# A change to a kernel

A Trainium2 kernel in Tile for eight cores. Each change is traced through the code before it is run; then its result is given, and at the end why.

## The inputs

From the reference program:

~~~python
D_MODEL = 1024
BATCH = 1
SEQ = 256
DEPTH = 2
SSM_WIDTH = 512
SSM_GROUP = 16
SSM_GROUPS = SSM_WIDTH // SSM_GROUP
SSM_STATE = 64
DT_MIN = 1e-3
DT_MAX = 1e-1
HEAD_DIM = 128
N_HEADS = D_MODEL // HEAD_DIM
N_KV_HEADS = 2
ATTN_WIDTH = N_HEADS * HEAD_DIM
KV_WIDTH = N_KV_HEADS * HEAD_DIM
IDX_HEADS = 8
IDX_DIM = 64
IDX_SCALE = (IDX_HEADS * IDX_DIM) ** -0.5
TOPK_MAX = 256
Q_BLOCK = 128
ROPE_THETA = 10000.0
D_FF = -(-8 * D_MODEL // (3 * 256)) * 256
DEEPNORM_ALPHA = (2 * DEPTH) ** 0.25
DEEPNORM_BETA = (8 * DEPTH) ** -0.25
LN_EPS = 1e-5
IN_SIZES = (SSM_WIDTH, ATTN_WIDTH, KV_WIDTH, KV_WIDTH, IDX_HEADS * IDX_DIM, IDX_DIM, IDX_HEADS, D_MODEL, D_MODEL)
IN_OFFSETS = [int(o) for o in np.cumsum(IN_SIZES)[:-1]]
D_IN = int(sum(IN_SIZES))
kernel_name = 'hybrid_s5_dsa_deepnorm_block'
~~~

The reference program's inputs, by name, type and shape, before any split over the cores:

~~~text
x: bfloat16 [1, 256, 1024]
c: bfloat16 [1, 1024]
w_cond: bfloat16 [2, 1024, 6144]
b_cond: bfloat16 [2, 6144]
w_in: bfloat16 [2, 1024, 4680]
ssm_lam_re: bfloat16 [2, 32, 64]
ssm_lam_im: bfloat16 [2, 32, 64]
ssm_log_dt: bfloat16 [2, 32]
ssm_b_re: bfloat16 [2, 32, 64, 16]
ssm_b_im: bfloat16 [2, 32, 64, 16]
ssm_c_re: bfloat16 [2, 32, 16, 64]
ssm_c_im: bfloat16 [2, 32, 16, 64]
ssm_d: bfloat16 [2, 512]
ssm_w_glu: bfloat16 [2, 512, 512]
ssm_b_glu: bfloat16 [2, 512]
p_ssm: bfloat16 [2, 512, 1024]
p_attn: bfloat16 [2, 1024, 1024]
w_out: bfloat16 [2, 1024, 1024]
ln1_g: bfloat16 [2, 1024]
ln1_b: bfloat16 [2, 1024]
w_gate_up: bfloat16 [2, 1024, 5632]
w_down: bfloat16 [2, 2816, 1024]
ln2_g: bfloat16 [2, 1024]
ln2_b: bfloat16 [2, 1024]
~~~

## The kernel

This version passes the check below. Parts that the changes do not touch are left out, as marked.

~~~python
import math
import numpy as np
import ml_dtypes
import concourse.bass as bass
from concourse import mybir
BF = ml_dtypes.bfloat16
bf16 = mybir.dt.bfloat16
f32 = mybir.dt.float32
OP = mybir.AluOpType
AF = mybir.ActivationFunctionType
A8 = ("core_a", "core_b", "hbm")
D, T, L = 1024, 256, 2
ALPHA = (2 * L) ** 0.25
# ... lines 14 to 19 left out
CH = [118, 117, 117]
# ... lines 21 to 42 left out
def _tables():
# ... lines 44 to 64 left out
    t["rotm"] = R.T.copy()
    r = rot(64)
    for p in range(2):
        m1 = np.zeros((128, 128))
        m2 = np.zeros((128, 128))
        m1[0:64, 64 * p : 64 * p + 64] = np.eye(64)
        m1[64:128, 64 * p : 64 * p + 64] = r.T
        m2[0:64, 64 * p : 64 * p + 64] = r
        m2[64:128, 64 * p : 64 * p + 64] = np.eye(64)
        t[f"s1_{p}"] = m1.T.copy()
        t[f"s2_{p}"] = m2.T.copy()
    t["bi4"] = np.tile(np.eye(32), (4, 4))
    sel = np.zeros((128, 4, 2, 32))
    dsel = np.zeros((128, 4, 2, 16))
    for g in range(4):
        for j in range(16):
# ... lines 81 to 90 stand in the diff
        self._tc, self._engine = tc, engine
    def __getattr__(self, name):
        call = getattr(self._engine, name)
        def run(*args, **kwargs):
            out = self._tc.keep_in_program_order(call(*args, **kwargs))
            self.__dict__["last"] = out.ins
            return out
        return run
def kernel(tc, ins, outs):
    nc = tc.nc
    pid = nc.partition_id()
    V, S, PE, SP, G = (InOrder(tc, e) for e in (nc.vector, nc.scalar, nc.tensor, nc.sync, nc.gpsimd))
    tb = _tables()
    cb = np.concatenate([tb[k] for k in BF_ORDER], 1).astype(BF)
    boff, o = {}, 0
    for k in BF_ORDER:
# ... lines 107 to 114 left out
    misc[:, 42] = np.where(ri == 0, 1.0, -1.0)
    misc[:, 43] = np.arange(128) % 32 < 16
    misc[:, 44] = np.arange(128) % 32 >= 16
    cf = np.concatenate([tb[k] for k in F_ORDER] + [misc], 1).astype(np.float32)
    qp, kp = np.arange(T)[:, None], np.arange(T)[None]
    cm = np.where(kp <= qp, 0.0, NEG).reshape(8, 1, 32, T)
    cm = np.tile(cm, (1, 4, 1, 1)).reshape(8 * 128, T).astype(BF)
    own = np.stack([tb["qidxc"], tb["qidxs"], tb["cosm"], tb["sinm"]], 1)
    own = own.reshape(128, 4, 8, 32).transpose(2, 0, 1, 3).reshape(8 * 128, 128).astype(np.float32)
    turns = []
    for r in range(8):
        h = slice(128 * (r // 4), 128 * (r // 4) + 128)
        k = r % 4 < 2
        turns.append(np.concatenate([tb["cosm"][:, h] if k else np.ones((128, 128)), tb["sinm"][:, h] * float(k)], 1))
    turns = np.concatenate(turns, 0).astype(np.float32)
    d_cb = nc.inline_tensor(cb, name="d_cb")
    d_id = nc.inline_tensor(np.eye(128).astype(BF), name="d_id")
    d_cf = nc.inline_tensor(cf, name="d_cf")
    d_cm = nc.inline_tensor(cm, name="d_cm")
    d_turn = nc.inline_tensor(turns, name="d_turn")
    d_own = nc.inline_tensor(own, name="d_own")
    with tc.sbuf_pool(name="k", bufs=1) as K, tc.sbuf_pool(name="w", bufs=1) as W, tc.sbuf_pool(
        name="w2", bufs=2
    ) as W2, tc.psum_pool(name="ps", bufs=7) as PS, tc.psum_pool(name="pw", bufs=1) as PW:
        def psum(name, dt=f32, n=512):
            return PS.tile([128, n], dt, name=name, tag="ps")
        def kt(shape, dt, name, tag=None):
            return K.tile(shape, dt, name=name, tag=tag or name)
        DOUBLE = ("fac0", "fac1", "fac2", "fth", "u", "uo", "st", "fap")
        def wt(shape, dt, name, tag=None):
            return (W2 if name in DOUBLE else W).tile(shape, dt, name=name, tag=tag or name)
        def flat(ap):
            while len(ap.shape) > 2:
                ap = ap.rearrange("p a b ... -> p (a b) ...") if len(ap.shape) > 3 else ap.rearrange("p a b -> p (a b)")
            return ap
        bufs = {}
        def xbuf(name, shape, dt=bf16):
            bufs[name] = kt(shape, dt, "x_" + name)
            return bufs[name]
        whole = {}
        for nm in ("ya", "ys", "yt", "mg", "u2", "act0", "act1", "act2", "un"):
# ... lines 156 to 162 stand in the diff
                for j in range(2):
                    bufs[f"{nm}{l}.{j}"] = whole[nm][:, :, 128 * j : 128 * j + 128]
        xbuf("q0", [128, 8, 32])
        bufs["q1"] = bufs["q0"]
        xbuf("kv0", [128, 8, 128])
        bufs["kv1"] = bufs["kv0"]
        for nm in ("st10", "st20", "st11", "st21"):
            xbuf(nm, [128, 8, 12], f32)
        for j in range(2):
            bufs[f"f{j}"] = whole[("ys", "yt")[j]]
        xbuf("mA", [128, 8, 2], f32)
# ... lines 174 to 176 left out
        wcond, w_in = ins["w_cond"], ins["w_in"]
# ... lines 178 to 182 left out
        S.dma_start(out=vrc[:], in_=ins["c"][0].rearrange("(a b) -> a b", b=128))
        idt = kt([128, 128], bf16, "idt")
        S.dma_start(out=idt[:], in_=d_id[:, :])
# ... lines 186 to 191 left out
        for q, nm in enumerate(("ssm_lam_re", "ssm_lam_im")):
            G.dma_start(out=vr3[8 * q : 8 * q + 8, 0:64], in_=ins[nm].rearrange("l g p -> (l g) p"))
        ldt = kt([128, 8], bf16, "ldt")
        G.dma_start(out=ldt[:], in_=ins["ssm_log_dt"].rearrange("l g -> (l g)").partition_broadcast(128))
        vr2 = kt([128, 128], bf16, "vr2")
        V.memset(vr2[:], 0.0)
        r0 = 8
        G.dma_start(out=vr2[r0 : r0 + 2, 0:64], in_=ins["ssm_d"][:, :])
# ... lines 200 to 205 left out
        r0 = 0
        for nm in ("ln1_g", "ln1_b", "ln2_g", "ln2_b"):
# ... lines 208 to 222 left out
        SP.dma_start(
            out=xo[:], in_=ins["x"][0].rearrange("(j p) c -> p j c", p=128)[:, :, bass.ds(pid * 128, 128)]
# ... lines 225 to 228 left out
        cst = {k: cbt[:, boff[k][0] : boff[k][1]] for k in BF_ORDER}
        cst["ident"] = ident
        cft = kt([128, cf.shape[1]], f32, "cft")
        kidx = cft[:, 0:256]
        misc_t = cft[:, 256:302]
        hsel = misc_t[:, 43:45]
        ntab, ph1, ph2, sgn = misc_t[:, 0:40], misc_t[:, 40:41], misc_t[:, 41:42], misc_t[:, 42:43]
        cmt = kt([128, 256], bf16, "cmt")
        ownt = kt([128, 4, 32], f32, "ownt")
        turnt = kt([128, 2, 128], f32, "turnt")
        def hold_for(t, behind):
            if behind:
                t = t[0:1, 0, 0:1] if len(t.shape) == 3 else t[0:1, 0, 0, 0:1]
                G.memset(t, 0.0)
        def load_idx(l, behind=None):
            return load_idx_a(l, (behind, behind)), load_wss(l, behind)
        def load_idx_a(l, behind):
            a = wt([128, 8, 584], bf16, "widx")
            for h in range(2):
                load_idx_half(l, a, h, behind[h])
            return a
        def load_idx_half(l, a, h, behind):
            hold_for(a[:, 4 * h : 4 * h + 4, :], behind)
            SP.dma_start(out=a[:, 4 * h : 4 * h + 4, :], in_=kview(w_in[l])[:, 4 * h : 4 * h + 4, 2048:2632])
        def load_wss(l, behind=None):
            e = wt([128, 8, 64], bf16, "wss")
            hold_for(e[:], behind)
            SP.dma_start(out=e[:], in_=kview(w_in[l])[:, :, bass.ds(pid * 64, 64)])
            return e
        def load_win(l, behind=None):
            d = wt([128, 8, 128], bf16, "wq")
            hold_for(d[:], behind)
            SP.dma_start(out=d[:], in_=kview(w_in[l])[:, :, bass.ds(pid * 128 + 512, 128)])
            b = wt([128, 8, 128], bf16, "wkv")
            hold_for(b[:], behind)
            SP.dma_start(out=b[:], in_=kview(w_in[l])[:, :, bass.ds((pid & 3) * 128 + 1536, 128)])
            return b, d
        def load_gates(l, behind=None):
            g = wt([128, 8, 2, 128], bf16, "wg")
            hold_for(g[:], behind)
            for i in range(2):
                SP.dma_start(
                    out=g[:, :, i, :], in_=kview(w_in[l])[:, :, bass.ds(pid * 128 + 2632 + 1024 * i, 128)]
# ... lines 272 to 299 stand in the diff
            SP.dma_start(out=pa[:], in_=kview(ins["p_attn"][l]))
            return pa
        def load_wo(l, behind=None):
            wo = wt([128, 8, 128], bf16, "wo")
# ... lines 304 to 313 stand in the diff
            return wt([128, 8, 3, 128], bf16, "wd")
        def load_wd(l, wd, behind=None):
            src = ins["w_down"][l].rearrange("(r x) c -> r x c", r=8)
            hold_for(wd[:], behind)
            SP.dma_start(
                out=wd[0:117].rearrange("p r t c -> p r (t c)"), in_=src[:, 0:351].rearrange("r (p t) c -> p r (t c)", t=3)
            )
            SP.dma_start(out=wd[117:118, :, 0, :], in_=src[:, 351:352].rearrange("r o c -> o r c"))
        def load_wc(blk, behind=None):
            w = wt([128, 8, 256], bf16, f"wc{blk % 3}")
            hold_for(w[:], behind)
            SP.dma_start(out=w[:], in_=kview(wcond[blk // 3])[:, :, bass.ds(pid * 256 + 2048 * (blk % 3), 256)])
            return w
        widx = wt([128, 8, 584], bf16, "widx")
        for h in range(2):
            load_idx_half(0, widx, h, None)
        S.dma_start(out=cft[:], in_=d_cf[:, :])
        for q, nm in enumerate(("ssm_c_re", "ssm_c_im")):
# ... lines 332 to 343 stand in the diff
            shared_outs=[b[:] for b in {id(b): b for n, b in bufs.items() if "." not in n and n not in ("f0", "f1")}.values()]
            + [whole[n][:] for n in HALVED],
            sems=len(bufs),
        ) as cc:
            sem = dict(zip(bufs, cc.sems))
            def exchange(name, dst, src, **pattern):
                with tc.issue_after(G.last):
                    inc = cc.remote_dma_broadcast_einops(dst, src, remote_sem=sem[name], **pattern)
                    cc.wait_inc(sem[name], inc, acquire=[bufs[name][:]])
            def gather(name, src, sub=128):
                exchange(name, bufs[name][0:sub, :, :], src[0:sub], repeat="R p f -> S p R f")
            def gather_half(name, j, src, sub=128):
                gather(f"{name}.{j}", src[:, 128 * j : 128 * j + 128], sub)
            def a2a(name, src):
                exchange(name, bufs[name][:], src, rearrange="R p S f -> S p R f")
            def warm(n, src, p=None):
                p = p or PW.tile([128, 512], f32, name="pwarm", tag="pwarm")
                for _ in range(n):
                    PE.matmul(p[:, 0:256], lhsT=src[:, 0:128], rhs=src[:, 0:256], start=True, stop=True)
# ... lines 363 to 392 left out
            pc0 = psum("pc0")
            cond_cols(wc0, pc0, 0)
            V.tensor_tensor(cnd[:, 0:2], pc0[:, 0:2], v1[:, 8:10], op=OP.add)
            sc0 = kt([128, 1], f32, "sc0")
            V.tensor_scalar(sc0[:], cnd[:, 1:2], 1.0, None, op0=OP.add)
            u0 = wt([128, 256], bf16, "u")
            V.tensor_scalar(u0[:], pxo[:, 0:256], sc0[:], cnd[:, 0:1], op0=OP.mult, op1=OP.add)
            gather("u0", u0[:])
            hold_for(ownt[:], "sent")
            SP.dma_start(out=ownt[:], in_=d_own[bass.ds(pid * 128, 128), :].rearrange("p (a b) -> p a b", a=4))
            SP.dma_start(out=cbt[:], in_=d_cb[:, :])
            SP.dma_start(out=cmt[:], in_=d_cm[bass.ds(pid * 128, 128), :])
            wss = load_wss(0)
            win = load_win(0)
            SP.dma_start(out=turnt[:], in_=d_turn[bass.ds(pid * 128, 128), :].rearrange("p (a b) -> p a b", a=2))
            load_glu(0)
            wg = load_gates(0)
            def cond_mm(blocks):
                p = psum("pcg")
                for i, wc in enumerate(blocks):
                    cond_cols(wc, p, 2 * i)
                return p
            def cond_gather(name, n, p):
                t = kt([128, 2 * n], f32, "t_" + name)
                V.tensor_copy(t[:], p[:, 0 : 2 * n])
                gather(name, t[:])
            def own_mod(name, n, col):
                src = bufs[name][:].rearrange("p r (b t) -> p b r t", t=2)
                m = kt([128, n, 16], f32, "m_" + name)
                for b in range(n):
                    V.tensor_copy(m[:, b, :].rearrange("p (r t) -> p r t", t=2), src[:, b])
                V.tensor_tensor(
                    cnd[:, col : col + 2 * n].unsqueeze(2),
                    m[:].rearrange("p b (h q) -> p (b h) q", h=2)[:, :, bass.ds(pid, 1)],
# ... lines 427 to 458 left out
            mg = kt([128, 8, 40], f32, "mg")
# ... lines 460 to 585 left out
            def scale_wd(wd, row, c):
                sz = CH[c]
                V.tensor_tensor(wd[0:sz, :, c], wd[0:sz, :, c], row[0:sz, :].unsqueeze(1).to_broadcast([sz, 8, 128]), op=OP.mult)
            def mixer(l, uT, widx, win, wg, post, hooks):
                widx, wss = widx
                wkv, wq = win
                def hook(name):
                    if name in hooks:
                        hooks[name]()
                uo = wt([128, 8, 32], bf16, "uo")
# ... lines 596 to 598 left out
                for k in range(8):
                    for e in range(2):
                        PE.matmul(
# ... lines 602 to 606 left out
                            tile_position=(0, 64 * e),
# ... lines 608 to 619 left out
                for j in range(4):
                    for k in range(8):
                        PE.matmul(
# ... lines 623 to 627 left out
                            tile_position=(0, 32 * j),
# ... lines 629 to 656 left out
                    V.tensor_scalar(dp[:, p, :], cst["bi4"], wsc[:, p : p + 1], None, op0=OP.mult)
# ... lines 658 to 671 left out
                for h in range(2):
                    o_ = pwk[64 * h : 64 * h + 64, 0:128]
                    ks = slice(128 * h, 128 * h + 128)
# ... lines 675 to 677 left out
                    for p in range(2):
                        PE.matmul(
# ... lines 680 to 684 left out
                            tile_position=(0, 64 * h),
# ... lines 686 to 702 left out
                for i in range(8):
# ... lines 704 to 708 left out
                    src = work[:] if i else pwk[:, 0:128]
# ... lines 710 to 735 left out
                def shifts():
                    for h in range(2):
                        pu = psum("pu")
                        for gg in range(2):
                            g = 2 * h + gg
                            for e in range(2):
                                for b2 in range(4):
                                    b = 2 * b2 + e
                                    PE.matmul(
# ... lines 745 to 749 left out
                                        tile_position=(0, 32 * b2),
                                    )
                        S.copy(flat(ub[:, 2 * h : 2 * h + 2]), pu[:])
                def turn(name, src, n):
                    p = psum(name)
                    for i, m_ in enumerate(("ident", "rotm")):
                        PE.matmul(p[:, 0:n], lhsT=cst[m_], rhs=flat(src[:, i]), start=i == 0, stop=i == 1)
# ... lines 757 to 759 left out
                hook("kern_a")
                hook("dd")
                pkr = turn("pkr", kcs, 128)
                S.copy(kvs[:], pkr[:, 0:128])
                gather(f"kv{l}", kvs[:])
                hook("kv")
                hook("kern_b")
                qg = bufs[f"q{l}"]
                qrs = wt([128, 2, 8, 32], bf16, "qrs")
                for q in range(2):
                    G.tensor_tensor(
# ... lines 771 to 781 stand in the diff
                        lhsT=dd[:, l, h, :],
                        rhs=zsp[:, 8 + 128 * h : 136 + 128 * h],
                        start=h == 0,
                        stop=False,
                        skip_group_check=True,
                    )
                def taps(a, c0, n, k0, last=False):
                    for g in range(4):
                        PE.matmul(
                            py[32 * g : 32 * g + 32, 128 - n : 128],
                            lhsT=hold["km"][:, g, a, k0 : k0 + 32],
# ... lines 793 to 795 left out
                            tile_position=(0, 32 * g),
# ... lines 797 to 813 left out
                for kv in range(2):
# ... lines 815 to 821 left out
                    PE.matmul(plg[kv][:, 0:256], lhsT=ident, rhs=selm[:], start=False, stop=True)
                y2 = wt([128, 128], bf16, "y2")
                for kv in range(2):
                    V.reduce_max(mx[:, kv : kv + 1], plg[kv][:, 0:256], axis=mybir.AxisListType.X, negate=True)
                    S.activation(
                        pr[:, kv, :], plg[kv][:, 0:256], AF.Exp, bias=mx[:, kv : kv + 1], accum_out=sm[:, kv : kv + 1]
                    )
                    if kv == 0:
                        V.scalar_tensor_tensor(y2[:], yth[:], 1.0, py[:, 0:128], op0=OP.add, op1=OP.mult)
                        gather(f"ys{l}", y2[:])
                vt = wt([128, 2, 256], bf16, "vt")
                pvt = psum("pvt", bf16, 1024)
                for j in range(2):
                    for kv in range(2):
# ... lines 836 to 876 stand in the diff
                    PE.matmul(pgl[:, 0:128], lhsT=glp[:, k, :], rhs=ysb[:, k, :], start=k == 0, stop=k == 7)
                ysig = wt([128, 128], f32, "ysig")
                S.activation(ysig[:], pgl[:, 0:128], AF.Tanh, bias=bg2[:, l : l + 1])
# ... lines 880 to 886 stand in the diff
                        PE.matmul(
                            pg[:, 256 * s : 256 * s + 256], lhsT=wg["wg"][:, k, s, :], rhs=uT[:, k, :], start=k == 0, stop=k == 7
                        )
# ... lines 890 to 908 stand in the diff
                    psp = psum(f"psp{j}")
                    for k in range(8):
                        PE.matmul(
# ... lines 912 to 917 stand in the diff
                warm(14, ya)
                hook("out")
                ph = [psum(f"ph{j}") for j in range(2)]
                for j in range(2):
                    residual(ph, j)
                for j in range(2):
                    for k in range(8):
                        PE.matmul(
                            ph[j][:, 0:128],
                            lhsT=bufs[f"mg{l}.{j}"][:, k, :],
                            rhs=post[1][:, k, :],
# ... lines 929 to 936 left out
            def stats(l, s, ph, side=None, nwarm=14):
                st = wt([128, 2, 6], f32, "st")
                for j in range(2):
                    V.bn_stats(st[:, j, :], ph[j][:, 0:128])
                nm = f"st{s + 1}{l}"
                gather(nm, flat(st[:]))
                if side:
                    side()
                warm(nwarm, xhi[:].rearrange("p j c -> p (j c)"))
                ev = bufs[nm][:].rearrange("p r (j s) -> p r j s", j=2)
                mv = wt([128, 2, 2], f32, "mv")
                for j in range(2):
                    V.bn_aggr(mv[:, j, :], ev[:, :, j, :])
                rs = wt([128, 2], f32, "rs")
                V.tensor_scalar(rs[:], mv[:, :, 1:2].rearrange("p a b -> p (a b)"), EPS, None, op0=OP.add)
                G.tensor_tensor(rs[:], rs[:], mhalf[:], op=OP.pow)
                return mv, rs
            def next_u(l, s, ph, mv, rs, name, pre=None, nwarm=16):
                xc = wt([128, 2, 128], f32, "xc")
                for j in range(2):
                    V.tensor_scalar(xc[:, j, :], ph[j][:, 0:128], mv[:, j, 0:1], None, op0=OP.subtract)
                xh = wt([128, 2, 128], bf16, "xh")
                V.tensor_scalar(xh[:, 0, :], xc[:, 0, :], rs[:, 0:1], None, op0=OP.mult)
                S.activation(xh[:, 1, :], xc[:, 1, :], AF.Copy, scale=rs[:, 1:2])
                u = wt([128, 256], bf16, "u")
                halved = name + ".0" in bufs
                p = [psum(f"pxt{j}", bf16, 1024) for j in range(2)]
                for j in range(2):
                    PE.transpose(p[j][:, 0:128], xh[:, j, :], ident)
                for j in range(2):
                    V.tensor_scalar(
                        u[:, 128 * j : 128 * j + 128],
                        p[j][:, 0:128],
                        lnG[:, l, s, 0:1],
                        lnG[:, l, s, 1:2],
                        op0=OP.mult,
                        op1=OP.add,
                    )
                    if halved:
                        gather_half(name, j, u[:])
                if not halved:
                    gather(name, u[:])
                if pre:
                    pre()
                warm(nwarm, flat(xh[:]))
                xr = wt([128, 2, 128], f32, "xr")
                for j in range(2):
                    V.scalar_tensor_tensor(
                        xr[:, j, :], xc[:, j, :], rs[:, j : j + 1], lnrf[:, 2 * s, l, :], op0=OP.mult, op1=OP.mult
                    )
                V.tensor_tensor(xr[:], xr[:], lnrf[:, 2 * s + 1, l, :].unsqueeze(1).to_broadcast([128, 2, 128]), op=OP.add)
                V.tensor_copy(flat(xhi[:]), flat(xr[:]))
                V.tensor_tensor(flat(xlo[:]), flat(xr[:]), flat(xhi[:]), op=OP.subtract)
                return [bufs[f"{name}.{j}"] for j in range(2)] if halved else bufs[name]
            def ffn(l, uT, w, steps):
                gu, wd = w
                for j in range(2):
                    for c, sz in enumerate(CH):
                        pp = []
                        for ab in range(2):
                            p = psum("pgu%d" % ab)
                            pp.append(p[0:sz, 0:128])
                            for k in range(8):
                                PE.matmul(pp[ab], lhsT=gu[:, k, ab, c::3], rhs=uT[j][:, k, :], start=k == 0, stop=k == 7)
                        th_ = wt([128, 128], f32, "fth")[0:sz, :]
                        S.activation(th_, pp[0], AF.Tanh, scale=0.5)
                        ap_ = wt([128, 128], f32, "fap")[0:sz, :]
                        V.scalar_tensor_tensor(ap_, th_, 1.0, pp[0], op0=OP.add, op1=OP.mult)
                        ac = wt([128, 128], bf16, f"fac{c}")
                        V.tensor_tensor(ac[0:sz, :], ap_, pp[1], op=OP.mult)
                        gather(f"act{c}{l}.{j}", ac[:], sub=sz)
                        if (j, c) in steps:
                            steps[j, c]()
                ph = [psum(f"phd{j}") for j in range(2)]
                for j in range(2):
                    residual(ph, j)
                for j in range(2):
                    for c, sz in enumerate(CH):
                        for k in range(8):
                            PE.matmul(
                                ph[j][:, 0:128],
                                lhsT=bufs[f"act{c}{l}.{j}"][0:sz, k, :],
                                rhs=wd[0:sz, k, c, :],
                                start=False,
                                stop=c == 2 and k == 7,
                                skip_group_check=True,
                            )
                return ph
            xhi = kt([128, 2, 128], bf16, "xhi")
            xlo = kt([128, 2, 128], bf16, "xlo")
# ... lines 1027 to 1030 left out
            warm(16, u0)
# ... lines 1032 to 1036 left out
            hold = {}
# ... lines 1038 to 1053 left out
            def dd0():
                for l in range(L):
                    for h in range(2):
                        G.tensor_scalar(
                            dd[:, l, h, :].rearrange("p (g h i) -> p g h i", g=4, h=2)[:, :, h],
                            cst["dsel"][0:64, :].rearrange("p (g h i) -> p g h i", g=4, h=2)[:, :, h],
# ... lines 1060 to 1067 left out
                y_factor(0, ctb, ysf, 0, V)
            def sort0b():
                hold["X"] = x_sum(hold["x0"], hold["x1"])
                y_factor(0, ctb, ysf, 1, V)
            gu, wd = new_gu(), new_wd()
            def ys0():
# ... lines 1074 to 1081 stand in the diff
            post = []
            def kern_a():
                S.activation(scratch[:], scratch[:], AF.Tanh)
                hold["pk"] = ssm_kernel_q(hold["X"], ysf, 0, {g: psum("pk") for g in range(4)})
            def kern_b():
                hold["km"] = new_km()
                ssm_kernel_out(ssm_kernel_q(hold["X"], ysf, 1, hold["pk"]), hold["km"])
            def kv0():
                hold["wcA"] = load_wc(1, "sent")
                post.append(load_pa(0, "sent"))
                post.append(load_wo(0, "sent"))
                xf0 = kt([128, 256], f32, "xf0")
                V.tensor_scalar(xf0[:], flat(xo[:]), ALPHA, None, op0=OP.mult)
                V.tensor_copy(flat(xhi[:]), xf0[:])
                V.tensor_tensor(flat(xlo[:]), xf0[:], flat(xhi[:]), op=OP.subtract)
            def mod0():
                cond_gather("mA", 1, hold["pcg"])
            def gates0():
                own_mod("mA", 1, 2)
# ... lines 1101 to 1107 stand in the diff
                    y_factor(1, hold["ct"], ysf, q, V)
# ... lines 1109 to 1118 stand in the diff
            def pre_u20():
# ... lines 1120 to 1126 stand in the diff
            def step1():
                scale_wd(wd, hold["row"], 0)
            def step2():
                cond_gather("mC", 1, cond_mm([hold["wcC"]]))
                scale_wd(wd, hold["row"], 1)
            def step3():
                scale_wd(wd, hold["row"], 2)
# ... lines 1134 to 1156 stand in the diff
            def cond1():
                hold["pcg"] = cond_mm(hold["wcD"])
            def mod1():
                cond_gather("mD", 2, hold["pcg"])
            def gates1():
                own_mod("mD", 2, 8)
                fold_ln(1, 0, 9)
                scale_wo(post1[1], gate_row(gate_diag(1, 0), 0))
                hold["dgt"] = gate_diag(1, 1)
            ph = mixer(
                1, u, (hold["widx"], hold["wss"]), hold["win"], hold, post1,
                {
                    "a2a": qsent1,
                    "ys": ys1,
# ... lines 1171 to 1182 stand in the diff
                scale_wd(wd, hold["row"], 1)
            def step3b():
                scale_wd(wd, hold["row"], 2)
            ph = ffn(1, u, (gu, wd), {(0, 2): step1, (1, 0): step2b, (1, 1): step3b})
            mv, rs = stats(1, 1, ph)
            xf = kt([128, 2, 128], bf16, "xf")
# ... lines 1189 to 1199 stand in the diff
                    out=outs[0][0][128 * j : 128 * j + 128, :], in_=flat(bufs[f"f{j}"][:])
                )
~~~

## The check

Each version is built for the chip and then run in the instruction-level simulator with its race detector on. The run must end, and the outputs must be finite and agree with the reference within bounds. A version can fail by a data race, a semaphore race, a deadlock, NaN or inf, wrong values, a read of memory that it has not written, or a refusal by the build. The simulator fills memory that was never written with NaN and refuses most reads of bytes that still belong to an earlier tile. Tile gives a tile its slot at its first write; tiles of one tag take their slots in the order in which the code first writes them, while other ready work may be reordered; a deadlock over slots is found when the kernel is built.

## Change 1, to the kernel above

~~~diff
--- before.py
+++ after.py
@@ -81,10 +81,16 @@
             for e in range(2):
                 sel[16 * g + j, g, e, 16 * e + j] = 1.0
                 dsel[16 * g + j, g, e, j] = 1.0
+    pick = np.zeros((128, 2, 4, 2, 16))
+    for p in range(128):
+        for e in range(2):
+            g, i = divmod(2 * (p % 32) + e, 16)
+            pick[p, e, g, :, i] = 1.0
+    t["pick"] = pick.reshape(128, 256)
     t["sel"] = sel.reshape(128, 256)
     t["dsel"] = dsel.reshape(128, 128)
     return t
-BF_ORDER = ["rotm", "s1_0", "s1_1", "s2_0", "s2_1", "bi4", "sel", "dsel"]
+BF_ORDER = ["rotm", "s1_0", "s1_1", "s2_0", "s2_1", "bi4", "sel", "dsel", "pick"]
 F_ORDER = ["kidx"]
 class InOrder:
     def __init__(self, tc, engine):
@@ -156,7 +162,7 @@
             whole[nm] = xbuf(nm + "0", [128, 8, 128 if nm in ("ys", "yt") else 256])
             bufs[nm + "1"] = bufs[nm + "0"]
         bufs["u0"] = bufs["un0"]
-        HALVED = ("mg", "u2", "act0", "act1", "act2")
+        HALVED = ("ya", "mg", "u2", "act0", "act1", "act2")
         for nm in HALVED:
             for l in range(L):
                 del bufs[nm + str(l)]
@@ -272,28 +278,42 @@
                 )
             return g
         def load_glu(l, behind=None):
-            hold_for(gl[:], behind)
+            hold_for(wp2[:], behind)
+            SP.dma_start(out=gl2[:], in_=ins["ssm_w_glu"][l].rearrange("(t p s) c -> p t s c", t=2, s=2))
+            SP.dma_start(out=wp2[:], in_=ins["p_ssm"][l].rearrange("(t p s) c -> p t s c", t=2, s=2))
+        def pick_rows(src, n, r0, nr):
+            p = psum("ppick")
+            for r in range(r0, r0 + nr):
+                q = 32 * (r % 4)
+                for e in range(2):
+                    PE.matmul(
+                        p[:, n * (r - r0) : n * (r - r0) + n],
+                        lhsT=cst["pick"][q : q + 32, 128 * e : 128 * e + 128],
+                        rhs=src[q : q + 32, r // 4, e, :],
+                        start=e == 0,
+                        stop=e == 1,
+                        tile_position=(q, 0),
+                    )
+            return p
+        def masked(h, out, in_, on_act=False):
+            if h and not on_act:
+                V.tensor_scalar(out, in_, hsel[:, h : h + 1], None, op0=OP.mult)
+            else:
+                S.activation(out, in_, AF.Copy, scale=hsel[:, h : h + 1])
+        def prep_glu():
+            p = pick_rows(gl2, 64, 0, 8)
             for h in range(2):
-                for g in range(4):
-                    SP.dma_start(
-                        out=gl[32 * g + 16 * h : 32 * g + 16 * h + 16],
-                        in_=ins["ssm_w_glu"][l].rearrange("(r g i) c -> g i r c", r=8, g=4)[g],
-                    )
-            for h in range(2):
-                for g in range(4):
-                    SP.dma_start(
-                        out=wps[32 * g + 16 * h : 32 * g + 16 * h + 16, h],
-                        in_=ins["p_ssm"][l].rearrange("(r g i) c -> g i r c", r=8, g=4)[g],
-                    )
-        def prep_glu():
-            for h in range(2):
-                G.tensor_scalar(
+                masked(
+                    h,
                     glp[:].rearrange("p r (g h i) -> p r g h i", g=4, h=2)[:, :, :, h, :],
-                    gl[:].rearrange("p r (g i) -> p r g i", g=4),
-                    hsel[:, h : h + 1],
-                    None,
-                    op0=OP.mult,
+                    p[:].rearrange("p (r g i) -> p r g i", g=4, i=16),
+                    on_act=True,
                 )
+        def prep_wps():
+            for t in range(2):
+                p = pick_rows(wp2, 128, 4 * t, 4)
+                for h in range(2):
+                    masked(h, wps[:, h, 4 * t : 4 * t + 4, :].rearrange("p r c -> p (r c)"), p[:])
         def load_pa(l, behind=None):
             pa = wt([128, 8, 128], bf16, "wpa")
             hold_for(pa[:], behind)
@@ -304,10 +324,12 @@
             hold_for(wo[:], behind)
             SP.dma_start(out=wo[:], in_=kview(ins["w_out"][l]))
             return wo
-        def load_gu(l, gu, i, behind=None):
-            hold_for(gu[:, :, i, :], behind)
+        def load_gu(l, gu, i, halves, behind=None):
             src = kview(ins["w_gate_up"][l])
-            SP.dma_start(out=gu[:, :, i, :], in_=src[:, :, bass.ds(pid * 352 + 2816 * i, 352)])
+            for h in halves:
+                ks = slice(4 * h, 4 * h + 4)
+                hold_for(gu[:, ks, i, :], behind)
+                SP.dma_start(out=gu[:, ks, i, :], in_=src[:, ks, bass.ds(pid * 352 + 2816 * i, 352)])
         def new_gu():
             return wt([128, 8, 2, 352], bf16, "wgu")
         def new_wd():
@@ -332,12 +354,12 @@
             S.dma_start(out=crow[:, 2 * q : 2 * q + 2, 0:64], in_=ins[nm].rearrange("l g i p -> (g i) l p"))
         glp = kt([128, 8, 128], bf16, "glp")
         wps = kt([128, 2, 8, 128], bf16, "wps")
-        gl = kt([128, 8, 64], bf16, "wgl")
+        gl2 = kt([128, 2, 2, 64], bf16, "gl2")
+        wp2 = kt([128, 2, 2, 128], bf16, "wp2")
         ones = kt([128, 256], bf16, "ones")
         V.memset(ones[:], 1.0)
-        for t in (wps, gl):
-            V.memset(t[:], 0.0)
-        lnrow = kt([128, 4, 2, 128], bf16, "lnrow")
+        lnr1 = kt([1, 4, 2, 128], bf16, "lnr1")
+        lnrow = kt([128, 2, 2, 128], bf16, "lnrow")
         lnrf = kt([128, 4, 2, 128], f32, "lnrf")
         with tc.collective(
             replica_groups=[list(range(8))],
@@ -771,11 +793,11 @@
                         qrs[:, q], qg[:], ownt[:, 2 + q, :].unsqueeze(1).to_broadcast([128, 8, 32]), op=OP.mult
                     )
                 kvb = bufs[f"kv{l}"]
-                prep_glu()
                 plg = [psum(f"plg{h}") for h in range(2)]
                 for p in plg:
                     PE.matmul(p[:, 0:256], lhsT=ident, rhs=cmt[:], start=True, stop=False)
                 py = psum("py")
+                prep_glu()
                 for h in range(2):
                     PE.matmul(
                         py[:, 0:128],
@@ -836,41 +858,42 @@
                         c = 128 * (2 * j + kv)
                         PE.transpose(pvt[:, c : c + 128], kvb[:, 2 + kv + 4 * j, :], ident)
                 S.copy(flat(vt[:]), pvt[:, 0:512])
-                hook("ys")
-                hook("cond")
-                warm(8, ones)
                 dg = wt([128, 2, 128], bf16, "dg")
-                ppt = psum("ppt")
+                pT = [wt([128, 2, 128], bf16, f"pT{kv}") for kv in range(2)]
+                ya = wt([128, 256], bf16, "ya")
+                ppt = []
                 for kv in range(2):
                     V.reciprocal(sm[:, kv : kv + 1], sm[:, kv : kv + 1])
                     V.tensor_scalar(dg[:, kv, :], ident, sm[:, kv : kv + 1], None, op0=OP.mult)
+                hook("ys")
+                for kv in range(2):
+                    ppt.append(psum(f"ppt{kv}"))
                     for j in range(2):
-                        c = 2 * kv + j
-                        PE.matmul(
-                            ppt[:, 128 * c : 128 * c + 128],
+                        PE.matmul(
+                            ppt[kv][:, 128 * j : 128 * j + 128],
                             lhsT=pr[:, kv, 128 * j : 128 * j + 128],
                             rhs=dg[:, kv, :],
                             start=True,
                             stop=True,
                         )
-                hook("mod")
-                pT = wt([128, 4, 128], bf16, "pT")
-                S.copy(flat(pT[:, 0:2]), ppt[:, 0:256])
-                V.tensor_copy(flat(pT[:, 2:4]), ppt[:, 256:512])
-                pya = psum("pya")
+                    if kv:
+                        V.tensor_copy(flat(pT[kv][:]), ppt[kv][:, 0:256])
+                    else:
+                        S.copy(flat(pT[kv][:]), ppt[kv][:, 0:256])
+                hook("cond")
                 for kv in range(2):
+                    pya = psum(f"pya{kv}")
                     for j in range(2):
                         PE.matmul(
-                            pya[:, 128 * kv : 128 * kv + 128],
+                            pya[:, 0:128],
                             lhsT=vt[:, j, 128 * kv : 128 * kv + 128],
-                            rhs=pT[:, 2 * kv + j, :],
+                            rhs=pT[kv][:, j, :],
                             start=j == 0,
                             stop=j == 1,
                         )
-                ya = wt([128, 256], bf16, "ya")
-                V.tensor_copy(ya[:], pya[:, 0:256])
-                gather(f"ya{l}", ya[:])
-                hook("mA")
+                    V.tensor_copy(ya[:, 128 * kv : 128 * kv + 128], pya[:, 0:128])
+                    gather_half(f"ya{l}", kv, ya[:])
+                hook("mod")
                 ysb = bufs[f"ys{l}"]
                 pgl = psum("pgl")
                 for k in range(8):
@@ -880,7 +903,8 @@
                 yt = wt([128, 128], bf16, "yt")
                 V.scalar_tensor_tensor(yt[:], ysig[:], 1.0, y2[:], op0=OP.add, op1=OP.mult)
                 gather(f"yt{l}", yt[:])
-                hook("ya")
+                hook("yt")
+                prep_wps()
                 pg = psum("pg")
                 for s in range(2):
                     for k in range(8):
@@ -890,19 +914,8 @@
                 tg = wt([128, 2, 256], f32, "tg")
                 S.activation(flat(tg[:]), pg[:], AF.Tanh, scale=0.5)
                 hook("gates")
-                pap = psum("pap")
-                yab = bufs[f"ya{l}"][:].rearrange("p r (h q) -> p h r q", h=8)
-                for h in range(8):
-                    PE.matmul(
-                        pap[:, 0:256].rearrange("p (r q) -> p r q", r=8),
-                        lhsT=post[0][:, h, :],
-                        rhs=yab[:, h],
-                        start=h == 0,
-                        stop=h == 7,
-                    )
+                ms = wt([128, 256], f32, "ms")
                 ma = wt([128, 256], f32, "ma")
-                V.scalar_tensor_tensor(ma[:], tg[:, 1, :], 1.0, pap[:, 0:256], op0=OP.add, op1=OP.mult)
-                ms = wt([128, 256], f32, "ms")
                 mgd = wt([128, 256], bf16, "mgd")
                 for j in range(2):
                     hs = slice(128 * j, 128 * j + 128)
@@ -912,6 +925,19 @@
                             psp[:, 0:128], lhsT=wps[:, j, k, :], rhs=bufs[f"yt{l}"][:, k, :], start=k == 0, stop=k == 7
                         )
                     V.scalar_tensor_tensor(ms[:, hs], tg[:, 0, hs], 1.0, psp[:, 0:128], op0=OP.add, op1=OP.mult)
+                yab = [bufs[f"ya{l}.{kv}"].rearrange("p r (h q) -> p h r q", h=4) for kv in range(2)]
+                for j in range(2):
+                    hs = slice(128 * j, 128 * j + 128)
+                    pap = psum(f"pap{j}")
+                    for h in range(8):
+                        PE.matmul(
+                            pap[:, 0:128].rearrange("p (r q) -> p r q", r=4),
+                            lhsT=post[0][:, h, :],
+                            rhs=yab[h // 4][:, h % 4, 4 * j : 4 * j + 4],
+                            start=h == 0,
+                            stop=h == 7,
+                        )
+                    V.scalar_tensor_tensor(ma[:, hs], tg[:, 1, hs], 1.0, pap[:, 0:128], op0=OP.add, op1=OP.mult)
                     V.tensor_tensor(mgd[:, hs], ma[:, hs], ms[:, hs], op=OP.add)
                     gather_half(f"mg{l}", j, mgd[:])
                 hook("mg")
@@ -1074,8 +1100,8 @@
                 hold["wcB"] = load_wc(2, "sent")
                 for q, nm in enumerate(("ln1_g", "ln1_b", "ln2_g", "ln2_b")):
                     SP.dma_start(
-                        out=lnrow[:, q, :, :].rearrange("p l c -> p (l c)"),
-                        in_=ins[nm].rearrange("l c -> (l c)").partition_broadcast(128),
+                        out=lnr1[:, q, :, :].rearrange("p l c -> p (l c)"),
+                        in_=ins[nm].rearrange("l c -> (l c)").unsqueeze(0),
                     )
             def cond0():
                 hold["pcg"] = cond_mm([hold["wcA"]])
@@ -1101,7 +1127,7 @@
                 scale_wo(post[1], gate_row(gate_diag(0, 0), 0))
             def mg0():
                 cond_gather("mB", 1, cond_mm([hold["wcB"]]))
-                load_gu(0, gu, 0, "sent")
+                load_gu(0, gu, 0, (1,), "sent")
                 fold_b(1, G)
                 hold["ct"] = expand_c(1)
                 for q in range(2):
@@ -1109,10 +1135,11 @@
             hooks = {
                 "uo": uo0, "qcs": qcs0, "a2a": a2a0, "sort": sort0, "sort2": sort0b, "z": z0, "dd": dd0, "ys": ys0,
                 "cond": cond0, "mod": mod0, "kern_a": kern_a, "kern_b": kern_b, "kv": kv0, "gates": gates0, "mg": mg0,
+                "yt": lambda: load_gu(0, gu, 0, (0,), "sent"),
             }
             ph = mixer(0, bufs["u0"], (widx, wss), win, {"wg": wg}, post, hooks)
             def side00():
-                load_gu(0, gu, 1, "sent")
+                load_gu(0, gu, 1, (0, 1), "sent")
                 own_mod("mB", 1, 4)
                 fold_ln(0, 0, 3)
             mv, rs = stats(0, 0, ph, side00)
@@ -1120,7 +1147,12 @@
                 load_wd(0, wd, "sent")
                 hold["dgt"] = gate_diag(0, 1)
                 hold["wcC"] = load_wc(3, "sent")
-                V.tensor_scalar(flat(lnrf[:]), flat(lnrow[:]), ALPHA, None, op0=OP.mult)
+                for q in range(2):
+                    p = psum("pln")
+                    PE.matmul(p[:], lhsT=ones[0:1, 0:128], rhs=flat(lnr1[:, 2 * q : 2 * q + 2]), start=True, stop=True)
+                    S.activation(flat(lnrf[:, 2 * q : 2 * q + 2]), p[:], AF.Copy, scale=ALPHA)
+                    if q:
+                        S.copy(flat(lnrow[:]), p[:])
             u = next_u(0, 0, ph, mv, rs, "u20", pre_u20, 9)
             hold["row"] = gate_row(hold["dgt"], 1)
             hold["X"] = x_sum(x_half(1, 0, G), x_half(1, 1, G), G)
@@ -1134,23 +1166,25 @@
                 own_mod("mC", 1, 6)
                 fold_ln(0, 1, 6)
             def step4():
-                hold["widx"] = load_idx_a(1, ("sent", "sent"))
+                hold["widx"] = wt([128, 8, 584], bf16, "widx")
+                load_idx_half(1, hold["widx"], 0, "sent")
             ph = ffn(0, u, (gu, wd), {(0, 1): step1, (0, 2): step2, (1, 0): step3, (1, 2): step4})
             hold["km"] = new_km()
             def side01():
+                load_idx_half(1, hold["widx"], 1, "sent")
                 hold["wss"] = load_wss(1, "sent")
                 ssm_kernel(hold["X"], ysf, hold["km"], (0, 1))
             mv, rs = stats(0, 1, ph, side01, 6)
             def pre_un0():
                 hold["win"] = load_win(1, "sent")
+                load_glu(1, "sent")
                 hold["wcD"] = [load_wc(4, "sent"), load_wc(5, "sent")]
                 ssm_kernel(hold["X"], ysf, hold["km"], (2, 3))
-            u = next_u(0, 1, ph, mv, rs, "un0", pre_un0, 5)
+            u = next_u(0, 1, ph, mv, rs, "un0", pre_un0, 9)
             gu, wd = new_gu(), new_wd()
             post1 = []
             def qsent1():
                 hold["wg"] = load_gates(1, "sent")
-                load_glu(1, "sent")
             def ys1():
                 post1.append(load_pa(1, "sent"))
                 post1.append(load_wo(1, "sent"))
@@ -1171,12 +1205,13 @@
                     "cond": cond1,
                     "mod": mod1,
                     "gates": gates1,
-                    "mg": lambda: load_gu(1, gu, 0, "sent"),
+                    "mg": lambda: load_gu(1, gu, 0, (1,), "sent"),
+                    "yt": lambda: load_gu(1, gu, 0, (0,), "sent"),
                 },
             )
             def pre_u21():
                 load_wd(1, wd, "sent")
-            mv, rs = stats(1, 0, ph, lambda: load_gu(1, gu, 1, "sent"))
+            mv, rs = stats(1, 0, ph, lambda: load_gu(1, gu, 1, (0, 1), "sent"))
             u = next_u(1, 0, ph, mv, rs, "u21", pre_u21, 9)
             hold["row"] = gate_row(hold["dgt"], 1)
             def step2b():
@@ -1189,11 +1224,11 @@
             xq = kt([128, 2, 128], f32, "xq")
             for j in range(2):
                 V.scalar_tensor_tensor(
-                    xq[:, j, :], ph[j][:, 0:128], mv[:, j, 0:1], lnrow[:, 2, 1, :], op0=OP.subtract, op1=OP.mult
+                    xq[:, j, :], ph[j][:, 0:128], mv[:, j, 0:1], lnrow[:, 0, 1, :], op0=OP.subtract, op1=OP.mult
                 )
             for j in range(2):
                 V.scalar_tensor_tensor(
-                    xf[:, j, :], xq[:, j, :], rs[:, j : j + 1], lnrow[:, 3, 1, :], op0=OP.mult, op1=OP.add
+                    xf[:, j, :], xq[:, j, :], rs[:, j : j + 1], lnrow[:, 1, 1, :], op0=OP.mult, op1=OP.add
                 )
                 gather(f"f{j}", xf[:, j, :])
                 (SP, S)[j].dma_start(
~~~

### Trace

1. Hunks in order.
- `_tables`: new `pick` [128,256], appended to `BF_ORDER`; `cb` grows by 512 B per partition.
- `HALVED` gains "ya": `ya{l}` becomes `ya{l}.0` and `ya{l}.1`, with their semaphores.
- `load_glu`: two contiguous DMAs into `gl2` and `wp2`. New `pick_rows` (PSUM tag "ps"), `masked`, `prep_glu`, `prep_wps`.
- `load_gu` takes `halves`.
- `gl` and the memsets of `wps`/`gl` go; `gl2`, `wp2`, `lnr1` [1,4,2,128] arrive; `lnrow` shrinks to [128,2,2,128].
- `prep_glu()` moves below the `plg` matmuls.
- The attention tail is split per kv; hooks `mA` and `ya` go, `yt` arrives; `pap` is split per token half.
- The layer-norm rows are broadcast by a K=1 matmul; load hooks move.

2. `pick` arithmetic. `"(t p s) c -> p t s c"` puts row 256t+2p+s at partition p. Block r needs rows 64r+16g+i, so t=r//4 and 2p+s=64(r%4)+16g+i, giving p=32(r%4)+(16g+i)//2. The table uses `divmod(2 * (p % 32) + e, 16)`, which returns exactly g and i. For r=0, e=0 and p=0, g=0, i=0. For r=5, q=32, t=1, p=40 and e=1, the local row is 17, so g=1, i=1, which is row 64*5+17. For r=7, p=127 and e=1, the local row is 63, g=3, i=15, and the row is 511. Both h copies get the value; the values are right.

3. Columns of `pick_rows`. `prep_glu` fills 8*64=512 fp32, one bank. `prep_wps` fills 4*128=512, also one bank. Each column group is start at e=0 and accumulate at e=1. The next group's start clears the bank's bits, but the earlier group is already closed, so in program order the sums survive.

4. Can the matmuls of `pick_rows` overlap in that bank? They carry `tile_position=(q, 0)` with `q = 32 * (r % 4)` and K=32. For r=0 both e steps use row tile 0 and write columns 0:64 of `p`. For r=1 the row tile is 32 and the columns are 64:128 of the same `p`. At r=2 the row tile is 64, at r=3 it is 96, and at r=4 it returns to 0. All sixteen matmuls write partitions 0..127 of one 2 KiB bank.

The Trainium skill's PSUM page states that different row tiles cannot access one PSUM bank at the same time, that software must synchronize them, and that two TensorE writes from different row tiles of one tiling mode into one bank × quadrant raise `PSUM_COLLISION`, or give silently wrong sums at 1 or 2 columns. Here each matmul has 64 or 128 columns.

5. Does anything order r=0,e=1 against r=1,e=0? Both are on PE through `InOrder`, whose `keep_in_program_order` fixes issue order. The tensor-engine page of the Trainium skill says that matmuls in distinct row groups run concurrently, with starts about 4 ns apart, although they start and complete in order. Issue order is therefore no exclusion. The dependency tracker gives two TensorE instructions on one bank queue order only, which is enough except across row tiles; the stated condition is a separate PSUM tile per row tile. `pick_rows` allocates one, `p = psum("ppick")`, before its r loop. No semaphore wait stands between the matmuls. Every other printed `tile_position` is `(0, 64 * e)`, `(0, 32 * j)`, `(0, 64 * h)`, `(0, 32 * b2)` or `(0, 32 * g)`: column tiles only. The hazard is new, and is met at the first `prep_glu()` of layer 0.

6. Does `masked` have legal operands? ACT and VectorE read `p` in PSUM, with `hsel` as a [128,1] scale; GpSimd no longer takes part, as PSUM requires. For `wps`, h=0 goes to ACT and h=1 to VectorE, both reading one bank; the bank tracker serializes two different engines.

7. Removed memsets. `wps` is now fully written by `prep_wps`: t=0,1 cover blocks 0:8, h=0,1 cover both planes. This precedes the `psp` matmuls. `glp` is written for both h before `pgl`. `gl2` and `wp2` cover all 128 partitions by DMA, so no byte is left unwritten.

8. `ya` halves. The kv half holds 4 heads × 32 queries. `yab[h // 4][:, h % 4, 4 * j : 4 * j + 4]` has shape [128,4,32], matching `pap`'s 128 columns. Heads 0, 3 and 7 map to (0,0), (0,3) and (1,3). `ma[:, hs]` and `ms[:, hs]` are written before `mgd[:, hs]`. `warm(14, ya)` finds `ya` allocated earlier and both halves written.

9. PSUM slots near `prep_glu`: `plg0`, `plg1`, `ppick`, and `py` make four of seven. `ppick` is now first written before `py`, matching the code's write order. `cond` holds `pcg` across `pya0` and `pya1` until `mod`, adding one slot; `ppt0` and `ppt1` are released by their copies. No slot cycle shows in printed lines.

10. Layer-norm rows. `lnr1[:, 2q:2q+2]` flattened is [1,512], K=1 with `ones[0:1, 0:128]`, one bank. q=1 leaves ln2_g at `lnrow[:,0]` and ln2_b at `lnrow[:,1]`; the final lines read `[:, 0, 1]` and `[:, 1, 1]`. Multiplication by one is exact. Other uses of `lnrow` in omitted lines cannot be checked.

11. Moved loads. `yt` loads k 0:4 of gate plane 0, `mg` k 4:8, and `side00` both halves of plane 1: all of `gu`. `widx` half 0 comes in `step4` and half 1 in `side01`, under the same tile, before the mixer. `hold_for` receives 3-D slices of `gu` and 4-D `wp2`, the two shapes it handles. `load_glu(1)` now runs after layer 0's reads in program order, so the tracker orders the overwrite.

12. Space: `pick` adds 512 B, `gl2` plus `wp2` minus `gl` adds 512, `lnr1` adds 2048, `lnrow` frees 1024. Growth is about 2 KiB; the total cannot be formed from printed lines.

13. Weighing. Indices, coverage and slots close. The fault left is the unsynchronized writes of four row tiles into the single bank of `ppick`, met at the first `prep_glu`. The forecast is a PSUM bank conflict, counted as a data race. The doubt is whether the detector applies the row-tile rule to matmuls in one queue; if it does not, the printed values would agree.

Verdict before the run: it fails with a data race (chance of passing: 27 in 100).

### Result

The version failed with a data race.

~~~text
concourse.bass_interp.WorkerRaceCondition: Worker process crashed during simulation: 1 (exit code 1), 2 (exit code 1), 3 (exit code 1), 4 (exit code 1), 5 (exit code 1), 6 (exit code 1), 7 (exit code 1), 8 (exit code 1)
Worker 1 raised bass_rust.PsumBankConflict: PSUM bank conflict (core 0): PE WRITE(ppick_654) and the earlier PE WRITE(ppick_654) both use PSUM bank 4, partitions 0-31, and nothing orders them: the earlier instruction is PE instruction #438 and engine PE is only synchronized with PE instructions through #422. PSUM collision: two Tensor Engine matmuls from different row tiles (stationary operands at SBUF partitions 0 and 32, tiling mode 32x128) write the same PSUM bank quadrant (partitions 0-127 and 0-127) without ordering. The PE array runs different row tiles of one tiling mode concurrently; o [cut]
Prior Instruction I-656 :  PE Matmult out=[dt.float32@ppick_654_set:[[512, 128], [1, 64]]] in=[dt.bfloat16@gl2_180_set+64:[[256, 32], [1, 64]], dt.bfloat16@cbt_167_set+1280:[[1408, 32], [1, 128]]] start_tensor_calc=False stop_tensor_calc=True tile_size=(32, 128) tile_position=(0, 0) ldweights=False  layer=timed_kernel
Current Instruction I-657 :  PE Matmult out=[dt.float32@ppick_654_set+64:[[512, 128], [1, 64]]] in=[dt.bfloat16@gl2_180_set+8192:[[256, 32], [1, 64]], dt.bfloat16@cbt_167_set+46208:[[1408, 32], [1, 128]]] start_tensor_calc=True stop_tensor_calc=False tile_size=(32, 128) tile_position=(32, 0) ldweights=False  layer=timed_kernel
Prior Instruction Traceback:
File "kernel.py", line 1140, in kernel
ph = mixer(0, bufs["u0"], (widx, wss), win, {"wg": wg}, post, hooks)
File "kernel.py", line 800, in mixer
prep_glu()
File "kernel.py", line 304, in prep_glu
p = pick_rows(gl2, 64, 0, 8)
~~~

## Trying a fix

Steps 4 and 5 found this fault: I-656 and I-657 are the r=0, e=1 and r=1, e=0 matmuls of `prep_glu`, row tiles 0 and 32, both into `ppick_654`, bank 4. A repair needs one PSUM tile per row tile; `prep_wps` shares the slip through `pick_rows`.

~~~diff
--- before.py
+++ after.py
@@ -282,13 +282,13 @@
             SP.dma_start(out=gl2[:], in_=ins["ssm_w_glu"][l].rearrange("(t p s) c -> p t s c", t=2, s=2))
             SP.dma_start(out=wp2[:], in_=ins["p_ssm"][l].rearrange("(t p s) c -> p t s c", t=2, s=2))
-        def pick_rows(src, n, r0, nr):
+        def pick_rows(src, n, k):
             p = psum("ppick")
-            for r in range(r0, r0 + nr):
-                q = 32 * (r % 4)
+            q = 32 * k
+            for t in range(2):
                 for e in range(2):
                     PE.matmul(
-                        p[:, n * (r - r0) : n * (r - r0) + n],
+                        p[:, n * t : n * t + n],
                         lhsT=cst["pick"][q : q + 32, 128 * e : 128 * e + 128],
-                        rhs=src[q : q + 32, r // 4, e, :],
+                        rhs=src[q : q + 32, t, e, :],
                         start=e == 0,
                         stop=e == 1,
@@ -302,17 +302,22 @@
                 S.activation(out, in_, AF.Copy, scale=hsel[:, h : h + 1])
         def prep_glu():
-            p = pick_rows(gl2, 64, 0, 8)
-            for h in range(2):
-                masked(
-                    h,
-                    glp[:].rearrange("p r (g h i) -> p r g h i", g=4, h=2)[:, :, :, h, :],
-                    p[:].rearrange("p (r g i) -> p r g i", g=4, i=16),
-                    on_act=True,
-                )
+            for k in range(4):
+                p = pick_rows(gl2, 64, k)
+                for h in range(2):
+                    masked(
+                        h,
+                        glp[:].rearrange("p (t k) (g h i) -> p t k g h i", k=4, g=4, h=2)[:, :, k, :, h, :],
+                        p[:, 0:128].rearrange("p (t g i) -> p t g i", g=4, i=16),
+                        on_act=True,
+                    )
         def prep_wps():
-            for t in range(2):
-                p = pick_rows(wp2, 128, 4 * t, 4)
+            for k in range(4):
+                p = pick_rows(wp2, 128, k)
                 for h in range(2):
-                    masked(h, wps[:, h, 4 * t : 4 * t + 4, :].rearrange("p r c -> p (r c)"), p[:])
+                    masked(
+                        h,
+                        wps[:, h].rearrange("p (t k) c -> p t k c", k=4)[:, :, k, :],
+                        p[:, 0:256].rearrange("p (t c) -> p t c", t=2),
+                    )
         def load_pa(l, behind=None):
             pa = wt([128, 8, 128], bf16, "wpa")
~~~

Each `ppick` now receives one row tile only, blocks k and k+4, and a reused slot waits for the copies out of its former tile. Four `ppick` beside `plg0`, `plg1` and `py` make seven of seven; each is emptied before the next in program order, so fewer free slots only delay. SBUF does not grow. The risks are a rearranged operand that the build refuses and a fault in the moved loads or attention tail that the conflict hid. Chance of passing: 80 in 100.

The patched version passed the check.

The run confirms that one row tile per `ppick` closes the conflict in `prep_glu` and `prep_wps` (not run on a chip). It cures the fault and keeps the change; it gives up fuller banks, with sixteen masked copies where six stood. The cause's "A repair needs one PSUM tile per row tile" is too strong: a zero-padded full-K operand would also do. The forecast's "seven of seven" counts printed tiles only, a guess about left-out lines.

## Why change 1 failed

The deciding rule is on the Trainium skill's PSUM page: different row tiles may not access one PSUM bank at the same time, and software must keep them apart. PE issue order does not. Before the change no row tiles were in play here: `prep_glu` was a GpSimd multiply on rows placed by DMA, `wps` was loaded by DMA, and the printed `tile_position` values were column tiles only.

A chip would be harmed too: that page gives error 1004 for such writes at 4 or more fp32 columns, and these have 64 or 128 (not run on a chip).

The trace in hindsight. The forecast was right. Steps 4 and 5 decided it, naming the very pair in the message. The recounts hold: sixteen matmuls in `prep_glu`, 512 columns in the bank, rows 337 and 511 in step 2, and 2048 B net growth in step 12. The result settles step 13's doubt: the detector does apply the row-tile rule within the PE queue. Steps 9, 10 and 12 lean partly on left-out lines (other live PSUM tiles, other readers of `lnrow`, the space total). The failing run stopped before the later places were reached. The patched version leaves the `ya` halves, the `lnr1` broadcast and the moved loads as the change made them, and passes with them together; none was tested alone.

To carry over. When a change adds matmuls with a row `tile_position`, check whether different row tiles write the same PSUM bank and quadrants without a wait. Within one tiling mode, PE program order and disjoint columns do not protect them; use a separate PSUM tile per row tile, a zero-padded full-K operand, or a wait for the earlier row tile's matmul to complete or an explicit drain.
